# A change to a kernel

A Trainium2 kernel in raw Bass for eight cores. Each change is traced through the code before it is run; then its result is given, and at the end why.

## The inputs

From the reference program:

~~~python
D_MODEL = 1024
BATCH = 8
SEQ = 2048
DEPTH = 1
DEC_BATCH = 32
DEC_SEQ = 32
PAST_LEN = 2048
CHUNK = 64
D_MIX = D_MODEL
RET_WIDTH = D_MIX // 2
RET_HEADS = 4
RET_DK = RET_WIDTH // RET_HEADS
RET_DV = RET_WIDTH // RET_HEADS
RET_ROPE_BASE = 10000.0
ATT_WIDTH = D_MIX - RET_WIDTH
ATT_HEADS = 8
ATT_DH = ATT_WIDTH // ATT_HEADS
ATT_ROT = ATT_DH // 4
IDX_HEADS = 8
IDX_DH = 64
IDX_ROT = IDX_DH // 4
TOPK_MAX = 256
ROPE_THETA = 500000.0
Q_BLOCK = 128
D_FF = 2816
LN_EPS = 1e-5
ALPHA = (2.0 * DEPTH) ** 0.25
BETA = (8.0 * DEPTH) ** -0.25
NEG = -1e30
IN_SIZES = (RET_WIDTH, RET_WIDTH, RET_HEADS * RET_DV, RET_HEADS * RET_DV,
            ATT_WIDTH, ATT_WIDTH, ATT_WIDTH, IDX_HEADS * IDX_DH, IDX_DH, IDX_HEADS)
IN_BETA = (1.0, 1.0, BETA, 1.0, 1.0, 1.0, BETA, 1.0, 1.0, 1.0)
D_IN = sum(IN_SIZES)
F32 = jnp.float32
def setup_inputs(seed: int = 0) -> dict:
    key = jax.random.key(seed)
    ks = jax.random.split(key, 32)
    nrm = jax.random.normal
    d_in_scale = jnp.asarray(np.concatenate([np.full((s,), b, np.float32) for s, b in zip(IN_SIZES, IN_BETA)]))
    return {
        'x_prompt': nrm(ks[0], (BATCH, SEQ, D_MODEL), F32),
        'x_sample': nrm(ks[1], (DEC_BATCH, DEC_SEQ, D_MODEL), F32),
        'c_prompt': nrm(ks[2], (BATCH, D_MODEL), F32),
        'c_sample': nrm(ks[3], (DEC_BATCH, D_MODEL), F32),
        'cache_k': nrm(ks[4], (DEPTH, DEC_BATCH, PAST_LEN, ATT_HEADS, ATT_DH), F32),
        'cache_v': nrm(ks[5], (DEPTH, DEC_BATCH, PAST_LEN, ATT_HEADS, ATT_DH), F32),
        'cache_idx_k': nrm(ks[6], (DEPTH, DEC_BATCH, PAST_LEN, IDX_DH), F32),
        'state_ret': nrm(ks[7], (DEPTH, DEC_BATCH, RET_HEADS, RET_DK, RET_DV), F32),
        'w_cond': nrm(ks[8], (DEPTH, D_MODEL, 9 * D_MODEL), F32) * (0.1 * D_MODEL ** -0.5),
        'b_cond': nrm(ks[9], (DEPTH, 9 * D_MODEL), F32) * 0.01,
        'ffn1_w_gate': nrm(ks[10], (DEPTH, D_MODEL, D_FF), F32) * D_MODEL ** -0.5,
        'ffn1_w_up': nrm(ks[11], (DEPTH, D_MODEL, D_FF), F32) * D_MODEL ** -0.5,
        'ffn1_w_down': nrm(ks[12], (DEPTH, D_FF, D_MODEL), F32) * (BETA * D_FF ** -0.5),
        'ln1_g': 1.0 + 0.02 * nrm(ks[13], (DEPTH, D_MODEL), F32),
        'ln1_b': 0.02 * nrm(ks[14], (DEPTH, D_MODEL), F32),
        'w_in': nrm(ks[15], (DEPTH, D_MODEL, D_IN), F32) * (D_MODEL ** -0.5) * d_in_scale,
        'w_out': nrm(ks[16], (DEPTH, D_MIX, D_MODEL), F32) * (BETA * D_MIX ** -0.5),
        'ln2_g': 1.0 + 0.02 * nrm(ks[17], (DEPTH, D_MODEL), F32),
        'ln2_b': 0.02 * nrm(ks[18], (DEPTH, D_MODEL), F32),
        'ffn2_w_gate': nrm(ks[19], (DEPTH, D_MODEL, D_FF), F32) * D_MODEL ** -0.5,
        'ffn2_w_up': nrm(ks[20], (DEPTH, D_MODEL, D_FF), F32) * D_MODEL ** -0.5,
        'ffn2_w_down': nrm(ks[21], (DEPTH, D_FF, D_MODEL), F32) * (BETA * D_FF ** -0.5),
        'ln3_g': 1.0 + 0.02 * nrm(ks[22], (DEPTH, D_MODEL), F32),
        'ln3_b': 0.02 * nrm(ks[23], (DEPTH, D_MODEL), F32),
    }
~~~

## The kernel

This version passes the check below. Parts that the changes do not touch are left out, as marked.

~~~python
import contextlib
import itertools
import numpy as np
import concourse.bass as bass
import concourse.mybir as mybir
from concourse.bass_utils import run_bass_kernel_spmd
F32 = mybir.dt.float32
BF16 = mybir.dt.bfloat16
AF = mybir.ActivationFunctionType
ALU = mybir.AluOpType
NT = 17
D = 1024
DFF = 2816
NFC = 22
DIN = 4168
ALPHA = 2.0 ** 0.25
# ... lines 17 to 43 left out
    for kind in range(2):
# ... lines 45 to 83 left out
OUT_SHAPES = {
    "y": [NT * 128, D], "newk": [NT * 128, 512], "newv": [NT * 128, 512], "newik": [NT * 128, 64],
# ... lines 86 to 93 stand in the diff
    "p2_ld", "pa_sb", "pc_sb", "pg_ps", "pv_ps", "q_ld", "q_st", "rc_ld", "rl_r", "rl_v", "rl_x", "rp_p", "rp_v", "rr_p",
    "rr_v", "rt_a", "rt_ps", "rx_ps", "rx_sb", "s0_ld", "s0_st", "s0_v", "s0b", "s32", "sbf", "sc_ps", "sg", "silu", "sn_ld",
    "sn_st", "st0", "st1", "st2", "st3", "st_out", "stm", "th", "thr", "tp_ps", "tp_sb", "up_ps", "vaug", "vs0", "vs1",
# ... lines 97 to 102 left out
    A = {}
    for n, s in IN_SHAPES.items():
        A[n] = nc.dram_tensor(n, s, F32, kind="ExternalInput").ap()
    for n, s in CONST_SHAPES.items():
        A[n] = nc.dram_tensor("k_" + n, s, F32, kind="ExternalInput").ap()
    for n, s in OUT_SHAPES.items():
        A[n] = nc.dram_tensor(n, s, F32, kind="ExternalOutput").ap()
# ... lines 110 to 127 left out
def _emit(nc, A, es0):
    pe, act, dve, pool, sp = nc.tensor, nc.scalar, nc.vector, nc.gpsimd, nc.sync
    s = {n: es0.enter_context(nc.semaphore(n)) for n in SEM_NAMES}
    serial = itertools.count()
    def sb(es, name, shape, dt=F32):
        return es.enter_context(nc.sbuf_tensor("s%d_%s" % (next(serial), name), shape, dt))
    def ps(es, name, shape, dt=F32):
        return es.enter_context(nc.psum_tensor("p%d_%s" % (next(serial), name), shape, dt))
    identf = sb(es0, "identf", [128, 128])
    identb = sb(es0, "identb", [128, 128], BF16)
    MODT = sb(es0, "MODT", [128, 72, 5])
# ... lines 139 to 141 left out
    X2S = nc.dram_tensor("x2s_scratch", [NT * 128, D], F32).ap()
    ORS = nc.dram_tensor("ors_scratch", [NT, 128, 512], BF16).ap()
    QTS = nc.dram_tensor("qts_scratch", [NT, 128, 512], BF16).ap()
# ... lines 145 to 156 stand in the diff
        with contextlib.ExitStack() as es:
            c5 = sb(es, "c5", [5, D])
            sc = sb(es, "sc", [5, D], BF16)
            scT = sb(es, "scT", [128, 8, 5], BF16)
            bcn = sb(es, "bcn", [72, 128])
            bT = sb(es, "bT", [128, 72])
            WC = [sb(es, "WC%d" % i, [128, 8, D], BF16) for i in range(2)]
            tps = ps(es, "tps", [128, 8, 8], BF16)
            bps = ps(es, "bps", [128, 72])
# ... lines 166 to 171 left out
            def cond_pool():
                for j in range(9):
                    if j >= 2:
                        pool.wait_ge(s["c_mps"], 8 * (j - 1))
                    pool.dma_start(out=WC[j % 2][:], in_=wc_v[:, :, j * D:(j + 1) * D]).then_inc(s[wcs[j % 2]], 16)
# ... lines 177 to 198 stand in the diff
                        for kc in range(8):
                            i = pe.matmul(mps[:, j * 8 + c, :], lhsT=WC[j % 2][:, kc, c * 128:(c + 1) * 128], rhs=scT[:, kc, :],
                                          start=(kc == 0), stop=(kc == 7))
                        i.then_inc(s["c_mps"], 1)
# ... lines 203 to 209 stand in the diff
                    dve.tensor_scalar_add(out=MODT[:, j * 8:(j + 1) * 8, :], in0=MODT[:, j * 8:(j + 1) * 8, :],
                                          scalar1=1.0).then_inc(s["c_modt"], 1)
                for j in (2, 5, 8):
                    dve.tensor_scalar(out=MODT[:, j * 8:(j + 1) * 8, :], in0=MODT[:, j * 8:(j + 1) * 8, :], scalar1=1.0,
                                      scalar2={2: 0.5, 5: 1.0, 8: 0.25}[j], op0=ALU.add, op1=ALU.mult).then_inc(s["c_modt"], 1)
# ... lines 215 to 221 left out
    def post_dve(P, t, q, yps, T, st, mv):
        kind = 0 if t < 16 else 1
        if q >= 2:
            dve.wait_ge(s["x_new"], q - 1)
        for half in range(2):
# ... lines 227 to 233 left out
        for half in range(2):
# ... lines 235 to 253 left out
        sp.dma_start(out=P["LNG"][:], in_=A[lng].partition_broadcast(128)).then_inc(s["ln_ldg"], 16)
        sp.dma_start(out=P["LNB"][:], in_=A[lnb].partition_broadcast(128)).then_inc(s["ln_ldb"], 16)
    def gate_pe(k, banks, GROW, SEL):
        jg = (2, 5, 8)[k]
        for half in range(2):
# ... lines 259 to 268 left out
        for half in range(2):
# ... lines 270 to 275 left out
        P["GB"] = sb(es, "GB", [128, 2, D])
# ... lines 277 to 286 left out
            WD = sb(es, "WD", [128, NFC, D], BF16)
            WG = [sb(es, "WG%d" % i, [128, 8, 256], BF16) for i in range(2)]
            WU = [sb(es, "WU%d" % i, [128, 8, 256], BF16) for i in range(2)]
            xmT = sb(es, "xmT", [128, 8, 768], BF16)
            H = sb(es, "H", [128, NFC, 768], BF16)
# ... lines 292 to 450 left out
    def mix_stage(P, K):
        WO, kT, Vaug, ikT2, IWA = K["WO"], K["kT"], K["Vaug"], K["ikT2"], K["IW"]
        with contextlib.ExitStack() as es:
# ... lines 454 to 512 left out
            def g_done(e, name, p):
                n = gu[(name, p)]
                e.wait_ge(s[gsb[n % 2]], n // 2 + 1)
# ... lines 516 to 790 left out
            def mix_pool():
# ... lines 792 to 809 left out
                for r in range(1, NT + 2):
# ... lines 811 to 820 left out
                    if b == 8:
                        pool.wait_ge(s["s0_st"], 64)
                        pool.wait_ge(s["op_ps"], 1)
# ... lines 824 to 832 stand in the diff
                        pool.tensor_scalar(out=hve[:], in0=hmv[:, :, 1], scalar1=LN_EPS, scalar2=None, op0=ALU.add).then_inc(s["hr"], 1)
# ... lines 834 to 933 left out
    def core_stage(P, K):
        WO, kT, Vaug, ikT2, IWA = K["WO"], K["kT"], K["Vaug"], K["ikT2"], K["IW"]
        with contextlib.ExitStack() as es:
# ... lines 937 to 943 left out
            MT = sb(es, "MT", [128, 16, 128], BF16)
# ... lines 945 to 950 left out
# ... lines 951 to 957 stand in the diff
            LN = {n: sb(es, n, [128, D]) for n in ("LNG", "LNB", "LNG3", "LNB3")}
            SR = sb(es, "SR", [128, NFC * D], BF16)
# ... lines 960 to 974 stand in the diff
            G = [ps(es, "G%d" % i, [128, 512]) for i in range(2)]
# ... lines 976 to 990 left out
# ... lines 991 to 999 stand in the diff
# ... lines 1000 to 1015 left out
            class Uses:
                def __init__(self):
# ... lines 1018 to 1033 stand in the diff
                    i = pe.transpose(Gb[u.g % 2][0:128, q, 0:src.shape[0]], src, identb[0:src.shape[0], 0:src.shape[0]])
                i.then_inc(s["gg_ps"], 1)
                u.g += 1
            def g_act(u, dst, n):
                act.wait_ge(s["gg_ps"], u.g + 1)
                act.copy(out=dst, in_=Gb[u.g % 2][:, 0:n, :] if n > 1 else Gb[u.g % 2][:, 0, :]).then_inc(s[gsb[u.g % 2]], 1)
                u.g += 1
            def g_dve(u, dst, n):
                dve.wait_ge(s["gg_ps"], u.g + 1)
                dve.tensor_copy(out=dst, in_=Gb[u.g % 2][:, 0:n, :] if n > 1 else Gb[u.g % 2][:, 0, :]).then_inc(s[gsb[u.g % 2]], 1)
                u.g += 1
# ... lines 1045 to 1202 left out
                    dve.tensor_reduce(out=BS[:, 0:1], in_=MX[p % 2][:, 0:nch], axis=mybir.AxisListType.X, op=ALU.max).then_inc(s["bq"], 1)
                    dve.tensor_reduce(out=BS[:, 1:2], in_=x[:, 0:320], axis=mybir.AxisListType.X, op=ALU.min).then_inc(s["bq"], 1)
                    dve.wait_ge(s["bq"], b + 2)
                    dve.tensor_tensor(out=BS[:, 2:3], in0=BS[:, 0:1], in1=BS[:, 1:2], op=ALU.subtract).then_inc(s["bq"], 1)
# ... lines 1207 to 1209 left out
                    dve.tensor_scalar(out=HK[:], in0=POW2[:], scalar1=BS[:, 2:3], scalar2=None, op0=ALU.mult).then_inc(s["bq"], 1)
                    dve.wait_ge(s["bq"], b + 4)
                    dve.tensor_tensor(out=BS[:, 3:4], in0=BS[:, 1:2], in1=HK[:, 0:1], op=ALU.add).then_inc(s["bq"], 1)
# ... lines 1213 to 1222 left out
                            dve.tensor_tensor(out=BS[:, 7:8], in0=BS[:, 3:4], in1=HK[:, it + 1:it + 2], op=ALU.subtract).then_inc(s["bq"], 1)
# ... lines 1224 to 1341 left out
            def s2m_act(p, u):
# ... lines 1343 to 1355 left out
                    return
# ... lines 1357 to 1366 stand in the diff
                t = SEQ[p]
                units, m0 = steps_of(t), u.m
                for step in range(len(units) + 3):
                    if step < len(units):
# ... lines 1371 to 1376 left out
                        act.activation(out=ev, in_=wv, func=AF.Exp, scale=0.125).then_inc(s["w_sb"], 1)
# ... lines 1378 to 1380 left out
                u.s2_w[p] = u.w
# ... lines 1382 to 1388 stand in the diff
                            g_dve(u, MTs[:, j0:j0 + 4, :], 4)
# ... lines 1390 to 1393 left out
                    u.mt[p] = u.g
# ... lines 1395 to 1407 stand in the diff
                    g_done(dve, n)
# ... lines 1409 to 1429 left out
                        dve.tensor_tensor(out=ev, in0=ev, in1=bc(MT[:, j:j + nk, :], 2, [128, nk, 4, 128]), op=ALU.mult).then_inc(s["mk"], 1)
# ... lines 1431 to 1522 left out
            def s2s_act(b, u):
                for n5 in range(5):
                    nk = 4 if n5 < 4 else 1
                    kv = 4 * b + n5
                    if nk == 4:
                        for k in range(4):
                            if k % 2 == 0:
                                if kv >= 2:
                                    act.wait_ge(s["w_ps"], u.kq[kv - 2])
                                g_act(u, kTs[kv % 2][:, k, :, :], 4)
                            else:
                                u.g += 1
                            yield
                    u.kq[kv if nk == 4 else -1] = u.w + 1
                    if nk == 4:
# ... lines 1538 to 1543 left out
                    act.activation(out=ev, in_=wv, func=AF.Exp, scale=0.125).then_inc(s["w_sb"], 1)
                    u.m += 1
                    u.w += 1
                    yield
                yield
                act.wait_ge(s["gg_ps"], u.g + 1)
                act.copy(out=OTs[:, :, 32 * b:32 * b + 32].rearrange("p (h i) q -> p i h q", h=2),
                         in_=Gb[u.g % 2][:, 0:2, 0:64].rearrange("p i (h q) -> p i h q", h=2)).then_inc(s[gsb[u.g % 2]], 1)
                u.g += 1
                u.ots[b] = u.g
                yield
            def s2s_dve(b, u):
# ... lines 1556 to 1563 left out
                late = None
                for n5 in range(5):
                    nk = 4 if n5 < 4 else 1
                    kv = 4 * b + n5
                    if nk == 4:
                        for k in range(4):
                            if k == 0 and late:
                                mask(*late)
                                late = None
# ... lines 1573 to 1640 left out
            def rb_pe(p, u):
# ... lines 1642 to 1656 left out
                for half in range(2):
                    g_free(u)
                    for c in range(8):
                        lhs = OR[:, c, :] if c < 4 else (OTs if p == 0 else OT)[:, c - 4, :]
# ... lines 1661 to 1666 stand in the diff
                yield
                yield
                for half in range(2):
                    pe.wait_ge(s["rl_x"], 4 * k + 4)
                    g_free(u)
                    for q in range(4):
                        kc = 4 * half + q
# ... lines 1674 to 1678 left out
                u.rb += 1
                yield
            def rb_dve(p, u):
# ... lines 1682 to 1718 stand in the diff
                u.rb += 1
                yield
            def rb_pool(p, u):
                k = u.rb
                m = mv[k % 2]
                if p:
                    u.g += 1
# ... lines 1726 to 1739 stand in the diff
                yield
# ... lines 1741 to 1757 left out
            def rb_act(p, u):
                k = u.rb
                late_act(u)
                if p:
                    if k:
                        act.wait_ge(s["gg_ps"], u.yl)
                    g_act(u, OT[:], 4)
                    u.ot[p] = u.g
# ... lines 1766 to 1776 stand in the diff
                    late_act(u)
                    if half == 0 and k:
                        act.wait_ge(s["xm_st"], 16 * k)
                    act.wait_ge(s["gg_ps"], u.g + 1)
                    for q in range(4):
                        kc = 4 * half + q
                        for (m, c0, c1) in seq_cols(SEQ[p]):
                            i = act.activation(out=XMo[:, kc, c0:c1], in_=G[u.g % 2][:, q * 128 + c0:q * 128 + c1], func=AF.Identity,
                                               scale=MODT[:, 56 + kc, m:m + 1], bias=MODT[:, 48 + kc, m:m + 1])
# ... lines 1786 to 1791 left out
            def rb_sp(p, u):
# ... lines 1793 to 1818 left out
                g_done(sp, u.g - 1)
                g_done(sp, u.g - 2)
                sp.dma_start(out=XMS[t], in_=XMo[:].rearrange("p a b -> p (a b)")).then_inc(s["xm_st"], 16)
# ... lines 1822 to 1836 stand in the diff
                return 7.0 * k[0] + 3.2 * k[1] + (19000 if k[1] > 256 else 0) + 7.6 * k[2] + 3000
            FSTEPS, done = [], 0
            for r in range(NT + 3):
# ... lines 1840 to 1842 left out
                else:
# ... lines 1844 to 1976 stand in the diff
                    pool.wait_ge(s["f_r"], 2 * q + 2)
                    pool.tensor_scalar(out=m[:, 3:4], in0=m[:, 0:1], scalar1=m[:, 2:3], scalar2=-1.0,
                                       op0=ALU.mult, op1=ALU.mult).then_inc(s["f_x"], 1)
                    pool.wait_ge(s["f_x"], 4 * q + 1)
                    pool.tensor_scalar(out=x[:], in0=x[:], scalar1=m[:, 2:3], scalar2=m[:, 3:4], op0=ALU.mult, op1=ALU.add).then_inc(s["f_x"], 1)
                    pool.wait_ge(s["f_x"], 4 * q + 2)
                    pool.tensor_tensor(out=x[:], in0=x[:], in1=LN["LNG3"][:], op=ALU.mult).then_inc(s["f_x"], 1)
                    pool.wait_ge(s["f_x"], 4 * q + 3)
                    pool.tensor_tensor(out=x[:], in0=x[:], in1=LN["LNB3"][:], op=ALU.add).then_inc(s["f_x"], 1)
                wd_v = A["f2d"].rearrange("(c p) n -> p c n", p=128)
                pool.wait_ge(s["gg_ps"], u.g)
# ... lines 1988 to 2004 stand in the diff
                    yield
            def ff_sp(u):
# ... lines 2007 to 2016 left out
                def store_y(q):
                    t = tile_of(q)
                    sp.wait_ge(s["f_x"], 4 * q + 4)
                    sp.dma_start(out=A["y"][t * 128:(t + 1) * 128, :], in_=XF[q % 2][:]).then_inc(s[fys[q % 2]], 16)
                    if q + 2 < NT:
# ... lines 2022 to 2057 stand in the diff
                for _ in range(4):
# ... lines 2059 to 2242 left out
~~~

## The check

Each version is built for the chip and then run in the instruction-level simulator with its race detector on. The run must end, and the outputs must be finite and agree with the reference within bounds. A version can fail by a data race, a semaphore race, a deadlock, NaN or inf, wrong values, a read of memory that it has not written, or a refusal by the build. The simulator fills memory that was never written with NaN and refuses most reads of bytes that still belong to an earlier tile.

## Change 1, to the kernel above

~~~diff
--- before.py
+++ after.py
@@ -86,8 +86,8 @@
     "stp": [4, 128, 128], "sts": [4, 4, 128, 128],
 }
 SEM_NAMES = (
-    "ac_ld", "bis", "bq", "c_bc", "c_bps", "c_bt", "c_c5", "c_eps", "c_idb", "c_idf", "c_ld", "c_modt", "c_mps", "c_sct",
-    "c_silu", "c_tps", "c_wc0", "c_wc1", "ci_ld0", "ci_ld1", "cn_ld", "dg_ps", "diag", "f_r", "f_v", "f_x", "fin", "fs",
+    "ac_ld", "bis", "bq", "c_bc", "c_bps", "c_c5", "c_eps", "c_idf", "c_ld", "c_modt", "c_mps", "c_act",
+    "c_tps", "c_wc0", "c_wc1", "ci_ld0", "ci_ld1", "cn_ld", "dg_ps", "diag", "f_r", "f_v", "f_x", "fin", "fs", "ge_fr0", "ge_fr1", "ge_m",
     "fs_st", "ga_sb", "gb_ps", "gb_sb", "gbl", "gbs", "gc_sb", "gg_ps", "gr_ps", "gr_sb", "gu_a", "gu_b", "h", "hn", "hr",
     "hr_c", "i_sb", "iq_ld0", "iq_ld1", "iq_st", "ks0", "ks1", "ks2", "ln_g", "ln_ldb", "ln_ldg", "ln_nm", "ln_r", "ln_v",
     "mk", "mnew", "neg", "nk_st0", "nk_st1", "nv_st", "on", "ones", "ones2", "op_ps", "or_ld", "or_st0", "or_st1", "orb",
@@ -145,12 +145,12 @@
     IQS = nc.dram_tensor("iqs_scratch", [NT, 128, 512], BF16).ap()
     XMS = nc.dram_tensor("xms_scratch", [NT, 128, D], BF16).ap()
     GBS = nc.dram_tensor("gbs_scratch", [128, D], F32).ap()
-    FGS = nc.dram_tensor("fgs_scratch", [11, 128, 4096], BF16).ap()
+    FGS = nc.dram_tensor("fgs_scratch", [22, 128, 2048], BF16).ap()
     SNS = nc.dram_tensor("sns_scratch", [128, 1160], BF16).ap()
     sp.dma_start(out=identf[:], in_=A["ident_f"]).then_inc(s["c_idf"], 16)
     sp.dma_start(out=ROWM[:], in_=A["rowm"]).then_inc(s["c_ld"], 16)
     act.wait_ge(s["c_idf"], 16)
-    act.copy(out=identb[:], in_=identf[:]).then_inc(s["c_idb"], 1)
+    act.copy(out=identb[:], in_=identf[:]).then_inc(s["c_act"], 1)
     pool.memset(mhalf[:], -0.5).then_inc(s["c_eps"], 1)
     pool.wait_ge(s["c_eps"], 1)
     def cond_stage():
@@ -177,22 +177,22 @@
                 pool.wait_ge(s["c_modt"], 7)
             def cond_act():
                 act.wait_ge(s["c_c5"], 16)
-                act.activation(out=sc[:], in_=c5[:], func=AF.Silu).then_inc(s["c_silu"], 1)
+                act.activation(out=sc[:], in_=c5[:], func=AF.Silu).then_inc(s["c_act"], 1)
                 act.wait_ge(s["c_tps"], 1)
-                act.copy(out=scT[:], in_=tps[:, :, 0:5]).then_inc(s["c_sct"], 1)
+                act.copy(out=scT[:], in_=tps[:, :, 0:5]).then_inc(s["c_act"], 1)
                 act.wait_ge(s["c_bps"], 1)
-                act.copy(out=bT[:], in_=bps[:]).then_inc(s["c_bt"], 1)
+                act.copy(out=bT[:], in_=bps[:]).then_inc(s["c_act"], 1)
                 act.wait_ge(s["c_modt"], 7)
             def cond_pe():
-                pe.wait_ge(s["c_idb"], 1)
-                pe.wait_ge(s["c_silu"], 1)
+                pe.wait_ge(s["c_act"], 1)
+                pe.wait_ge(s["c_act"], 2)
                 for kc in range(8):
                     i = pe.transpose(tps[:, kc, 0:5], sc[:, kc * 128:(kc + 1) * 128], identb[0:5, 0:5])
                 i.then_inc(s["c_tps"], 1)
                 pe.wait_ge(s["c_idf"], 16)
                 pe.wait_ge(s["c_bc"], 16)
                 pe.transpose(bps[:], bcn[:], identf[0:72, 0:72]).then_inc(s["c_bps"], 1)
-                pe.wait_ge(s["c_sct"], 1)
+                pe.wait_ge(s["c_act"], 3)
                 for j in range(9):
                     pe.wait_ge(s[wcs[j % 2]], 16 * (j // 2 + 1))
                     for c in range(8):
@@ -203,7 +203,7 @@
                 pe.wait_ge(s["c_modt"], 7)
             def cond_dve():
                 dve.wait_ge(s["c_mps"], 72)
-                dve.wait_ge(s["c_bt"], 1)
+                dve.wait_ge(s["c_act"], 4)
                 dve.tensor_tensor(out=MODT[:], in0=mps[:], in1=bc(bT[:], 2, [128, 72, 5]), op=ALU.add).then_inc(s["c_modt"], 1)
                 dve.wait_ge(s["c_modt"], 1)
                 for j in (1, 4, 7):
@@ -824,9 +824,10 @@
                         pool.dma_start(out=WO[:], in_=A["w_out"].rearrange("(kc p) n -> p kc n", p=128)).then_inc(s["wo"], 16)
                     if 2 <= b < 13:
                         for i, w in enumerate(("f2g", "f2u")):
-                            pool.dma_start(out=FGS[b - 2][:, 2048 * i:2048 * (i + 1)].rearrange("p (kc n) -> p kc n", kc=8),
-                                           in_=A[w].rearrange("(kc p) n -> p kc n", p=128)[:, :, 256 * (b - 2):256 * (b - 1)]
-                                           ).then_inc(s["fs_st"], 16)
+                            for h2 in range(2):
+                                pool.dma_start(out=FGS[2 * b - 4 + h2][:, 1024 * i:1024 * (i + 1)].rearrange("p (kc n) -> p kc n", kc=8),
+                                               in_=A[w].rearrange("(kc p) n -> p kc n", p=128)[:, :, 256 * (b - 2) + 128 * h2:256 * (b - 2) + 128 * (h2 + 1)]
+                                               ).then_inc(s["fs_st"], 16)
                     if 0 <= c < NT:
                         pool.wait_ge(s["hn"], 8 * c + 8)
                         pool.wait_ge(s["hr"], 2 * c) if c else None
@@ -951,7 +952,7 @@
             OT = sb(es, "OT", [128, 4, 128], BF16)
             OR = sb(es, "OR", [128, 4, 128], BF16)
             XR = sb(es, "XR", [128, D])
-            T = sb(es, "Tr", [128, 512])
+            GE = [sb(es, "GE%d" % i, [128, 512]) for i in range(2)]
             st = sb(es, "st", [128, 2, 6])
             mv = [sb(es, "mv%d" % i, [128, 5]) for i in range(2)]
             GB = sb(es, "GB", [128, 3, D])
@@ -960,15 +961,15 @@
             WD = SR[:, :].rearrange("p (c n) -> p c n", c=NFC)
             HB = sb(es, "HB", [128, NFC * 256], BF16)
             H = HB[:, :].rearrange("p (c n) -> p c n", c=NFC)
-            WGU = [sb(es, "WGU%d" % i, [128, 2, 8, 256], BF16) for i in range(2)]
-            WB = WGU[0][:].rearrange("p a b n -> p (a b n)")
+            WGU = sb(es, "WGU", [128, 3, 2, 8, 128], BF16)
+            WB = WGU[:].rearrange("p s a b n -> p (s a b n)")
             MTs = WB[:, 0:2176].rearrange("p (k n) -> p k n", n=128)
             Mnew, OTs = WB[:, 2176:2304], WB[:, 2304:2816].rearrange("p (i n) -> p i n", i=4)
             OATs = WB[0:64, 2816:3072].rearrange("p (i n) -> p i n", i=4)
             xmT = sb(es, "xmT", [128, 2, 8, 128], BF16)
             XMo = sb(es, "XMo", [128, 8, 128], BF16)
             SELc = XMo[:].rearrange("p a b -> p (a b)").bitcast(F32)[0:5, 0:256].rearrange("p (a n) -> p a n", a=2)
-            S = sb(es, "S", [128, 256])
+            S = [sb(es, "S%d" % i, [128, 256]) for i in range(2)]
             XF = [sb(es, "XF%d" % i, [128, D]) for i in range(2)]
             fst = sb(es, "fst", [128, 2, 6])
             fmv = [sb(es, "fmv%d" % i, [128, 5]) for i in range(2)]
@@ -991,9 +992,9 @@
             GROW = I[0][0:5, 0:D]
             GB1 = I[1][:, 0:D]
             iql = ("iq_ld0", "iq_ld1")
-            xfl, fys, fws, fds = ("x_ld0", "x_ld1"), ("st0", "st1"), ("st2", "st3"), ("wd0", "wd1", "wd2", "wd3")
-            X0, Y0, W0, D0 = (80, 64), (80, 64), (64, 64), 16
-            gsb, kss, vss = ("ga_sb", "gc_sb"), ("ks0", "ks1", "ks2"), ("vs0", "vs1", "vs2")
+            xfl, fys, fws, fds = ("x_ld0", "x_ld1"), ("st0", "st1"), ("st2", "st3", "x_ld2"), ("wd0", "wd1", "wd2", "wd3")
+            X0, Y0, W0, D0 = (80, 64), (80, 64), (64, 64, 64), 16
+            gsb, gef, kss, vss = ("ga_sb", "gc_sb"), ("ge_fr0", "ge_fr1"), ("ks0", "ks1", "ks2"), ("vs0", "vs1", "vs2")
             xrl, x2s = ("xr_ld0", "xr_ld1"), ("x2_st0", "x2_st1")
             def keys_of(t):
                 return 2080 if t == 16 else 128 * (t + 1)
@@ -1018,16 +1019,19 @@
                     self.g = self.w = self.v = self.m = self.passes = self.rb = 0
                     self.s1s_w, self.s2_w, self.mt, self.ot, self.y = {}, {}, {}, {}, {}
                     self.loads = None
-                    self.gu, self.fd, self.rbx, self.t_last, self.late = {}, {}, {}, None, None
+                    self.gu, self.fd, self.rbx, self.late, self.late2 = {}, {}, {}, None, []
+                    self.e = self.gm = 0
+                    self.gk, self.eu = {}, {}
                     self.ks, self.kq, self.vv, self.ots, self.rbg, self.fin = {}, {}, {}, {}, {}, {}
             def g_done(e, n):
                 e.wait_ge(s[gsb[n % 2]], n // 2 + 1)
             def g_free(u):
                 if u.g >= 2:
                     pe.wait_ge(s[gsb[u.g % 2]], u.g // 2)
-            def t_free(u):
-                if u.t_last:
-                    dve.wait_ge(s[u.t_last[0]], u.t_last[1])
+                if u.g - 2 in u.gk:
+                    pe.wait_ge(s["th"], u.gk[u.g - 2])
+            def e_done(e, n):
+                e.wait_ge(s[gef[n % 2]], n // 2 + 1)
             def g_pe(u, blocks):
                 g_free(u)
                 for q, src in enumerate(blocks):
@@ -1357,10 +1361,7 @@
                 act.wait_ge(s["mk"], u.m) if u.m else None
                 for j0 in range(0, t + 1, 4):
                     nb = min(4, t + 1 - j0)
-                    if j0 % 8:
-                        u.g += 1
-                    else:
-                        g_act(u, MT[:, j0:j0 + nb, :] if nb > 1 else MT[:, j0, :], nb)
+                    g_act(u, MT[:, j0:j0 + nb, :] if nb > 1 else MT[:, j0, :], nb)
                     yield
                 u.mt[p] = u.g
             def s2_act(p, u):
@@ -1382,7 +1383,6 @@
                 yield
             def s2m_dve(p, u):
                 t = SEQ[p]
-                late_dve(u)
                 if t == 16:
                     for j0 in range(0, 16, 4):
                         if j0 % 8:
@@ -1395,13 +1395,8 @@
                     yield
                     u.s2_w[p] = u.w
                     return
-                dve.wait_ge(s["mk"], u.m) if u.m else None
                 for j0 in range(0, t + 1, 4):
-                    nb = min(4, t + 1 - j0)
-                    if j0 % 8:
-                        g_dve(u, MT[:, j0:j0 + nb, :] if nb > 1 else MT[:, j0, :], nb)
-                    else:
-                        u.g += 1
+                    u.g += 1
                     yield
                 u.mt[p] = u.g
                 for n in range(u.mt[p] - (t + 4) // 4, u.mt[p]):
@@ -1661,6 +1656,7 @@
                         i = pe.matmul(G[u.g % 2][:, :], lhsT=lhs, rhs=WO[:, c, half * 512:(half + 1) * 512], start=(c == 0), stop=(c == 7))
                     i.then_inc(s["gg_ps"], 1)
                     u.g += 1
+                    u.e += 1
                     yield
                 u.y[p] = u.g
                 yield
@@ -1682,37 +1678,31 @@
                 k = u.rb
                 kd = 1 if p == 0 else 0
                 m = mv[k % 2]
-                late_dve(u)
                 if p:
                     u.g += 1
                     u.ot[p] = u.g
                 yield
-                dve.wait_ge(s[xrl[k % 2]], 16 * (k // 2 + 1))
+                es_ = []
                 for half in range(2):
-                    hs = slice(half * 512, (half + 1) * 512)
-                    late_dve(u)
-                    t_free(u)
-                    dve.wait_ge(s["gg_ps"], u.g + 1)
-                    dve.tensor_tensor(out=T[:], in0=G[u.g % 2][:, :], in1=GB[:, kd, hs], op=ALU.mult).then_inc(s[gsb[u.g % 2]], 1)
-                    g_done(dve, u.g)
-                    dve.scalar_tensor_tensor(out=XR[:, hs], in0=XR[:, hs], scalar=ALPHA, in1=T[:],
-                                             op0=ALU.mult, op1=ALU.add).then_inc(s["rl_v"], 1)
-                    u.t_last = ("rl_v", 5 * k + half + 1)
+                    late_dve(u, u.e - 2)
+                    u.late2.append(("rb", k, half, kd, u.g, u.e))
+                    es_.append(u.e)
                     u.g += 1
+                    u.e += 1
                     yield
                 u.y[p] = u.g
                 yield
+                late_dve(u, u.e)
                 for half in range(2):
-                    dve.wait_ge(s["rl_v"], 5 * k + 2)
+                    e_done(dve, es_[half])
                     dve.bn_stats(out=st[:, half, :], in_=XR[:, half * 512:(half + 1) * 512]).then_inc(s["rl_v"], 1)
-                dve.wait_ge(s["rl_v"], 5 * k + 4)
+                dve.wait_ge(s["rl_v"], 3 * k + 2)
                 if k >= 2:
                     dve.wait_ge(s["rl_x"], 4 * (k - 1))
                 dve.bn_aggr(out=m[:, 0:2], in_=st[:].rearrange("p a b -> p (a b)")).then_inc(s["rl_v"], 1)
                 yield
                 yield
                 for half in range(2):
-                    late_dve(u)
                     u.g += 1
                     yield
                 u.rbx[k] = u.g
@@ -1726,14 +1716,17 @@
                     u.ot[p] = u.g
                 yield
                 for half in range(2):
+                    late_pool(u)
                     u.g += 1
+                    u.e += 1
                     yield
                 u.y[p] = u.g
+                late_pool(u)
                 if k == 0:
                     pool.wait_ge(s["ln_ldg"], 48)
                     pool.wait_ge(s["ln_ldb"], 48)
                 yield
-                pool.wait_ge(s["rl_v"], 5 * k + 5)
+                pool.wait_ge(s["rl_v"], 3 * k + 3)
                 pool.tensor_scalar(out=m[:, 4:5], in0=m[:, 1:2], scalar1=LN_EPS, scalar2=None, op0=ALU.add).then_inc(s["rl_r"], 1)
                 pool.wait_ge(s["rl_r"], 2 * k + 1)
                 pool.tensor_tensor(out=m[:, 2:3], in0=m[:, 4:5], in1=MHALF, op=ALU.pow).then_inc(s["rl_r"], 1)
@@ -1766,11 +1759,14 @@
                 yield
                 for half in range(2):
                     late_act(u)
+                    u.late = ("copy", u.g, u.e, 512)
                     u.g += 1
+                    u.e += 1
                     yield
                 u.yl = u.g
                 u.y[p] = u.g
                 yield
+                late_act(u)
                 yield
                 yield
                 for half in range(2):
@@ -1822,15 +1818,16 @@
                 u.rb += 1
                 yield
             RBO = [p for r in range(NT + 3) for p in ([r - 3] if 1 <= r - 3 < NT else []) + ([0] if r - 3 == SAMPLE_RB else [])]
+            LAG = 2
             BLOCKS = [list(range(i, min(i + 2, NT))) for i in range(0, NT, 2)]
             def tile_of(q):
                 return SEQ[RBO[q]]
-            ends = list(itertools.accumulate(NFC + 4 * len(b) for b in BLOCKS))
+            ends = list(itertools.accumulate(NFC + LAG + 4 * len(b) for b in BLOCKS))
             left_in = [(SAMPLE_RB if p == 0 else p) + 3 for p in RBO]
             def most_steps(r):
                 if r <= max(left_in[0], left_in[1], SAMPLE_RB + 3):
                     return 0
-                lim = [ends[q // 2 - 1] - 9 for q in range(2, NT) if left_in[q] >= r]
+                lim = [ends[q // 2 - 1] - LAG - 9 for q in range(2, NT) if left_in[q] >= r]
                 return min(lim + [ends[-1] + 4])
             def weight(r):
                 k = [keys_of(SEQ[p]) if 0 <= p < NT else 0 for p in (r, r - 1, r - 2)]
@@ -1844,133 +1841,170 @@
                     n = 0
                 FSTEPS.append(n)
                 done += n
+            def h_done(u, j, c):
+                for par in range(2):
+                    es_ = [u.eu[(j, x)] for x in range(c + 1) if u.eu[(j, x)] % 2 == par]
+                    if es_:
+                        e_done(pe, es_[-1])
             def ff_pe(u):
                 fw = 0
                 for j, blk in enumerate(BLOCKS):
                     nt = 128 * len(blk)
                     for c in range(NFC):
-                        slot = (fw // 2) % 2
-                        if c % 2 == 0:
-                            pe.wait_ge(s[fws[slot]], W0[slot] + 16 * (fw // 4 + 1))
+                        slot = fw % 3
+                        pe.wait_ge(s[fws[slot]], W0[slot] + 16 * (fw // 3 + 1))
                         if c == 0:
                             pe.wait_ge(s["xm_ld"], 16 * (blk[-1] + 1))
                         g_free(u)
                         for part in range(2):
                             for kc in range(8):
                                 i = pe.matmul(G[u.g % 2][:, 256 * part:256 * part + nt].rearrange("p (l n) -> p l n", n=128),
-                                              lhsT=WGU[slot][:, part, kc, (c % 2) * 128:(c % 2 + 1) * 128], rhs=xmT[:, 0:len(blk), kc, :],
+                                              lhsT=WGU[:, slot, part, kc, :], rhs=xmT[:, 0:len(blk), kc, :],
                                               start=(kc == 0), stop=(kc == 7))
                         i.then_inc(s["gg_ps"], 1)
+                        fw += 1
+                        u.gk[u.g] = fw
+                        u.eu[(j, c)] = u.e
                         u.g += 1
+                        u.e += 1
                         u.gu[(j, c)] = u.g
-                        fw += 1
+                        yield
+                    for _ in range(LAG):
                         yield
                     for li, q in enumerate(blk):
-                        for half in range(2):
-                            yield
+                        for q4 in range(4):
                             g_free(u)
                             for c in range(NFC):
-                                if li == 0 and half == 0:
+                                if li == 0 and q4 == 0:
                                     if c in (0, 20, 21):
-                                        g_done(pe, u.gu[(j, max(c, 19))] - 1)
+                                        h_done(u, j, max(c, 19))
                                     if j == 0 and c in (0, 6, 12, 17):
                                         pe.wait_ge(s[fds[(0, 6, 12, 17).index(c)]], D0 + 16)
-                                i = pe.matmul(G[u.g % 2][:, :], lhsT=H[:, c, li * 128:(li + 1) * 128], rhs=WD[:, c, half * 512:(half + 1) * 512],
+                                i = pe.matmul(G[u.g % 2][:, 0:256], lhsT=H[:, c, li * 128:(li + 1) * 128], rhs=WD[:, c, q4 * 256:(q4 + 1) * 256],
                                               start=(c == 0), stop=(c == NFC - 1))
                             i.then_inc(s["gg_ps"], 1)
                             u.g += 1
-                            u.fd[(q, half)] = u.g
+                            u.e += 1
+                            u.fd[(q, q4)] = u.g
                             yield
                 for _ in range(4):
                     yield
             def late_act(u):
                 if u.late:
-                    j, c, n, nt = u.late
+                    kind, n, e, w = u.late
                     u.late = None
+                    g, o = G[n % 2], GE[e % 2]
                     act.wait_ge(s["gg_ps"], n + 1)
-                    if j + c:
-                        g_done(act, u.gu[(j, c - 1) if c else (j - 1, NFC - 1)] - 1)
-                    act.activation(out=S[:, 0:nt], in_=G[n % 2][:, 0:nt], func=AF.Tanh, scale=0.5).then_inc(s["th"], 1)
-            def late_dve(u):
-                if u.late and u.late[0] == "down":
-                    q, half, n = u.late[1:]
+                    if kind == "copy":
+                        if e >= 2:
+                            e_done(act, e - 2)
+                        act.copy(out=o[:, 0:w], in_=g[:, 0:w]).then_inc(s[gsb[n % 2]], 1)
+                    else:
+                        k = kind
+                        if k >= 2:
+                            act.wait_ge(s["fs"], 2 * (k - 1))
+                        act.activation(out=S[k % 2][:, 0:w], in_=g[:, 0:w], func=AF.Tanh, scale=0.5).then_inc(s["th"], 1)
+                        if e >= 2:
+                            e_done(act, e - 2)
+                        act.copy(out=o[:].rearrange("p (a n) -> p a n", a=2)[:, :, 0:w],
+                                 in_=g[:].rearrange("p (a n) -> p a n", a=2)[:, :, 0:w]).then_inc(s[gsb[n % 2]], 1)
+            def late_dve(u, upto):
+                while u.late2 and u.late2[0][-1] <= upto:
+                    kind, q, part, kd, n, e = u.late2.pop(0)
+                    w = 512 if kind == "rb" else 256
+                    hs = slice(part * w, (part + 1) * w)
+                    g_done(dve, n)
+                    if kind == "ff" and kd == 1:
+                        dve.wait_ge(s["gbl"], 16)
+                    dve.tensor_tensor(out=GE[e % 2][:, 0:w], in0=GE[e % 2][:, 0:w], in1=GB[:, kd, hs], op=ALU.mult).then_inc(s["ge_m"], 1)
+                    u.gm += 1
+                    dve.wait_ge(s["ge_m"], u.gm)
+                    if kind == "rb":
+                        x = XR
+                        if part == 0:
+                            dve.wait_ge(s[xrl[q % 2]], 16 * (q // 2 + 1))
+                    else:
+                        x = XF[q % 2]
+                        if part == 0:
+                            dve.wait_ge(s[xfl[q % 2]], X0[q % 2] + 16 * (q // 2 + 1))
+                    dve.scalar_tensor_tensor(out=x[:, hs], in0=x[:, hs], scalar=ALPHA, in1=GE[e % 2][:, 0:w],
+                                             op0=ALU.mult, op1=ALU.add).then_inc(s[gef[e % 2]], 1)
+            def late_pool(u):
+                if u.late:
+                    j, c, n, e, w = u.late
                     u.late = None
-                    kd = 1 if tile_of(q) == 16 else 2
-                    hs = slice(half * 512, (half + 1) * 512)
-                    dve.wait_ge(s["gg_ps"], n + 1)
-                    t_free(u)
-                    dve.tensor_tensor(out=T[:], in0=G[n % 2][:, :], in1=GB[:, kd, hs], op=ALU.mult).then_inc(s[gsb[n % 2]], 1)
-                    g_done(dve, n)
-                    if half == 0:
-                        dve.wait_ge(s[xfl[q % 2]], X0[q % 2] + 16 * (q // 2 + 1))
-                    dve.scalar_tensor_tensor(out=XF[q % 2][:, hs], in0=XF[q % 2][:, hs], scalar=ALPHA, in1=T[:],
-                                             op0=ALU.mult, op1=ALU.add).then_inc(s["f_v"], 1)
-                    u.t_last = ("f_v", 5 * q + half + 1)
-                elif u.late:
-                    j, c, n, nt = u.late
-                    u.late = None
-                    g, k = G[n % 2], NFC * j + c
+                    k, g, up = NFC * j + c, GE[e % 2][:, 0:w], GE[e % 2][:, 256:256 + w]
+                    g_done(pool, n)
+                    pool.tensor_tensor(out=up, in0=g, in1=up, op=ALU.mult).then_inc(s["fs"], 1)
+                    pool.wait_ge(s["th"], k + 1)
+                    pool.wait_ge(s["fs"], 2 * k + 1)
+                    pool.tensor_tensor(out=g, in0=S[k % 2][:, 0:w], in1=up, op=ALU.mult).then_inc(s["fs"], 1)
                     if c == 0 and j:
-                        dve.wait_ge(s["gg_ps"], u.fd[(BLOCKS[j - 1][-1], 1)])
-                    dve.wait_ge(s["th"], k + 1)
-                    dve.scalar_tensor_tensor(out=S[:, 0:nt], in0=S[:, 0:nt], scalar=1.0, in1=g[:, 0:nt],
-                                             op0=ALU.add, op1=ALU.mult).then_inc(s["fs"], 1)
-                    dve.wait_ge(s["fs"], k + 1)
-                    dve.tensor_tensor(out=H[:, c, 0:nt], in0=S[:, 0:nt], in1=g[:, 256:256 + nt], op=ALU.mult).then_inc(s[gsb[n % 2]], 1)
+                        pool.wait_ge(s["gg_ps"], u.fd[(BLOCKS[j - 1][-1], 3)])
+                    pool.wait_ge(s["fs"], 2 * k + 2)
+                    pool.tensor_tensor(out=H[:, c, 0:w], in0=g, in1=up, op=ALU.add).then_inc(s[gef[e % 2]], 1)
             def ff_act(u):
                 for j, blk in enumerate(BLOCKS):
                     nt = 128 * len(blk)
                     for c in range(NFC):
                         late_act(u)
-                        u.late = (j, c, u.g, nt)
+                        u.late = (NFC * j + c, u.g, u.e, nt)
                         u.g += 1
+                        u.e += 1
                         u.gu[(j, c)] = u.g
                         yield
+                    for _ in range(LAG):
+                        late_act(u)
+                        yield
                     for q in blk:
-                        for half in range(2):
+                        for q4 in range(4):
                             late_act(u)
+                            u.late = ("copy", u.g, u.e, 256)
+                            u.g += 1
+                            u.e += 1
                             yield
-                            u.g += 1
-                            yield
+                late_act(u)
                 for _ in range(4):
                     yield
             def ff_dve(u):
                 def stats(q):
                     for half in range(2):
-                        dve.wait_ge(s["f_v"], 5 * q + 2)
+                        e_done(dve, u.eu[(q, 2 * half)])
+                        e_done(dve, u.eu[(q, 2 * half + 1)])
                         dve.bn_stats(out=fst[:, half, :], in_=XF[q % 2][:, half * 512:(half + 1) * 512]).then_inc(s["f_v"], 1)
-                    dve.wait_ge(s["f_v"], 5 * q + 4)
+                    dve.wait_ge(s["f_v"], 3 * q + 2)
                     if q >= 2:
                         dve.wait_ge(s["f_x"], 4 * (q - 1))
                     dve.bn_aggr(out=fmv[q % 2][:, 0:2], in_=fst[:].rearrange("p a b -> p (a b)")).then_inc(s["f_v"], 1)
                 for j, blk in enumerate(BLOCKS):
-                    nt = 128 * len(blk)
                     for c in range(NFC):
-                        late_dve(u)
+                        late_dve(u, u.e - 2)
                         if j and c == 1:
                             stats(blk[0] - 1)
-                        u.late = (j, c, u.g, nt)
                         u.g += 1
+                        u.e += 1
                         u.gu[(j, c)] = u.g
                         yield
+                    for _ in range(LAG):
+                        yield
                     for li, q in enumerate(blk):
-                        for half in range(2):
-                            late_dve(u)
+                        for q4 in range(4):
+                            late_dve(u, u.e - 2)
+                            if li == 1 and q4 == 1:
+                                stats(blk[0])
+                            u.late2.append(("ff", q, q4, 1 if tile_of(q) == 16 else 2, u.g, u.e))
+                            u.eu[(q, q4)] = u.e
+                            u.g += 1
+                            u.e += 1
                             yield
-                            if li == 1 and half == 0:
-                                stats(blk[0])
-                            u.late = ("down", q, half, u.g)
-                            u.g += 1
-                            u.fd[(q, half)] = u.g
-                            yield
-                late_dve(u)
+                late_dve(u, u.e)
                 stats(NT - 1)
                 for _ in range(4):
                     yield
             def ff_pool(u):
                 def normed(q):
                     m, x = fmv[q % 2], XF[q % 2]
-                    pool.wait_ge(s["f_v"], 5 * q + 5)
+                    pool.wait_ge(s["f_v"], 3 * q + 3)
                     pool.tensor_scalar(out=m[:, 4:5], in0=m[:, 1:2], scalar1=LN_EPS, scalar2=None, op0=ALU.add).then_inc(s["f_r"], 1)
                     pool.wait_ge(s["f_r"], 2 * q + 1)
                     pool.tensor_tensor(out=m[:, 2:3], in0=m[:, 4:5], in1=MHALF, op=ALU.pow).then_inc(s["f_r"], 1)
@@ -1988,17 +2022,25 @@
                 for i, (a, b) in enumerate(((0, 6), (6, 12), (12, 17), (17, 22))):
                     pool.dma_start(out=WD[:, a:b, :], in_=wd_v[:, a:b, :]).then_inc(s[fds[i]], 16)
                 for j, blk in enumerate(BLOCKS):
+                    nt = 128 * len(blk)
                     for c in range(NFC):
+                        late_pool(u)
                         if j and c == 2:
                             normed(blk[0] - 1)
+                        u.late = (j, c, u.g, u.e, nt)
                         u.g += 1
+                        u.e += 1
+                        yield
+                    for _ in range(LAG):
+                        late_pool(u)
                         yield
                     for li, q in enumerate(blk):
-                        for half in range(2):
-                            yield
-                            if li == 1 and half == 0:
+                        for q4 in range(4):
+                            if li == 1 and q4 == 2:
                                 normed(blk[0])
                             u.g += 1
+                            u.e += 1
+                            u.fd[(q, q4)] = u.g
                             yield
                 normed(NT - 1)
                 for _ in range(4):
@@ -2022,36 +2064,36 @@
                         sp.wait_ge(s[fys[q % 2]], Y0[q % 2] + 16 * (q // 2 + 1))
                         load_x(q + 2)
                 def load_w(n):
-                    if n >= 2:
-                        j, c = (n - 2) // 11, 2 * ((n - 2) % 11) + 1
-                        sp.wait_ge(s["gg_ps"], u.gu[(j, c)])
-                    if n < 11 * len(BLOCKS):
-                        sp.dma_start(out=WGU[n % 2][:].rearrange("p a b n -> p (a b n)"), in_=FGS[n % 11]).then_inc(s[fws[n % 2]], 16)
+                    if n >= 3:
+                        sp.wait_ge(s["gg_ps"], u.gu[((n - 3) // NFC, (n - 3) % NFC)])
+                    if n < NFC * len(BLOCKS):
+                        sp.dma_start(out=WGU[:, n % 3, :, :, :].rearrange("p a b n -> p (a b n)"), in_=FGS[n % NFC]).then_inc(s[fws[n % 3]], 16)
                 sp.wait_ge(s["gg_ps"], u.g)
-                sp.wait_ge(s["rl_v"], 5 * u.rb)
-                sp.wait_ge(s["fs_st"], 16 * 22)
+                sp.wait_ge(s["rl_v"], 3 * u.rb)
+                sp.wait_ge(s["fs_st"], 16 * 44)
                 sp.dma_start(out=GB[:, 1, :], in_=GBS[:, :]).then_inc(s["gbl"], 16)
                 load_m(0)
                 load_w(0)
                 load_w(1)
+                load_w(2)
                 load_x(0)
                 load_x(1)
                 for j, blk in enumerate(BLOCKS):
                     for c in range(NFC):
+                        if j and c == 1:
+                            store_y(blk[0] - 2)
                         if j and c == 5:
                             store_y(blk[0] - 1)
                         u.g += 1
                         u.gu[(j, c)] = u.g
-                        if c % 2 and 11 * j + c // 2 + 2 < 11 * len(BLOCKS):
-                            load_w(11 * j + c // 2 + 2)
+                        load_w(NFC * j + c + 3)
                         yield
                     if j + 1 < len(BLOCKS):
                         load_m(j + 1)
+                    for _ in range(LAG):
+                        yield
                     for li, q in enumerate(blk):
-                        for half in range(2):
-                            yield
-                            if li == 1 and half == 1:
-                                store_y(blk[0])
+                        for q4 in range(4):
                             u.g += 1
                             yield
                 store_y(NT - 1)
~~~

### Trace

1. Hunks in the diff's order.
   - Semaphore list: `c_bt`, `c_idb`, `c_sct`, `c_silu` go; `c_act`, `ge_fr0`, `ge_fr1`, `ge_m` come.
   - `FGS` becomes 22 slabs of 2048.
   - `cond_*`: four semaphores become counts 1 to 4 of `c_act`.
   - `mix_pool`: four FGS DMAs per `b` instead of two.
   - Core buffers: `T` goes; `GE[2]`, `S[2]` come; `WGU` is one tile with three slots; `fws` gains `x_ld2`.
   - `Uses`/`g_free`: new counters `e`, `gm`, `gk`, `eu`; PE also waits `th`.
   - `s2m_*`: ACT does all MT copies when t<16.
   - `rb_*`: ACT copies G to GE, DVE works from GE, `rl_v` goes 5 to 3 per tile.
   - `ff_*`: Pool forms H, down parts become 256 wide, `LAG` is 2, and stores and loads move.

2. `c_act`: ACT increments at identb, silu, scT, bT. The Trainium skill says ScalarE is strict FIFO, so 1, 2, 3, 4 name those writes. PE waits 1, 2, then 3; DVE waits 4. The third follows `c_tps`, which PE raises after waiting only for 2, so there is no cycle. One engine increments, so each value has one meaning.

3. FGS: b runs 2..12, giving 11*2*2 = 44 DMAs, and `16 * 44` matches. At b=12, h2=1 the slab is 21 and the columns are 2688..2815. Inside a slab, part i starts at 1024*i with kc by 128, which is the order (a b n) of a `WGU` slot. PE reads `WGU[:, slot, part, kc, :]`. Correct.

4. Weight slots: `load_w(n)` waits for step n-3, then writes slot n%3; PE waits `64 + 16*(fw//3+1)`. For n=3 the wait is `gu[(0,0)]`, set just before the call in that trip. For n=197 the wait is (8,18), and n=198..200 only wait. One DMA per semaphore is in flight. Does `x_ld2` exist with base 64? Its declaration and earlier uses are left out. Seventeen tiles over four semaphores give 80, 64, 64, 64, which fits the shown bases `X0=(80,64)` and old `W0=(64,64)` for `st2`, `st3`. That makes 64 consistent, though not proven by a printed line.

5. WB: MTs through OATs end at 3072 of 6144 elements, in slots 0 and 1. The loads into both follow `sp.wait_ge(s["gg_ps"], u.g)`, as did the old load covering the whole of `WGU[0]`. Space: GE adds 2048 bytes, S adds 1024, WGU drops 4096; the total shrinks.

6. GE reuse. Each e has one ACT copy and one release: Pool's H add, or DVE's scalar_tensor_tensor. ACT waits `e_done(act, e - 2)`. Could the two engines' releases on one parity swap? Release e+2 needs the copy of e+2 through `g_done`, and that copy waited for release e, so they are ordered. rb_pe, rb_act, rb_dve, rb_pool and all four ff generators advance `u.e` at the same places; SP never uses it.

7. G reuse: PE waits `gsb` for slot n-2, and `th` if it was an up step. `gk` holds k+1, the tanh count for step k. ACT reads G for tanh and then for the copy. The DVE no longer reads these G results, and GpSimd touches only SBUF: GE, S, H. No PSUM operand reaches it.

8. Pool arithmetic at step k: up=g*up (fs 2k+1), g=tanh*up (fs 2k+2), H=g+up. That equals (1+tanh)*g*up, the old value. Waits separate the three. ACT rewrites S[k%2] after fs >= 2(k-1), meaning step k-2's second multiply. For k=2 that is 2, correct. With nt=128 in the last block, ACT copies columns 0..127 and 256..383, the ones Pool reads.

9. H: at c=0, j>0 Pool waits for `fd[(last,3)]` before the first overwrite; later c follow it in Pool's queue. PE's `h_done` for 19 takes the last e of each parity among c<=19, then repeats for 20 and 21. Interleaved rb steps change e but `eu` records the real one. Pool emits c=21 in the first LAG step, before PE's down step.

10. Deadlock by deferral. At down step e DVE has emitted through e-2; ACT's copy of e needs exactly e-2. At the end of a segment E-1 and E stay pending, while ACT needs only E-3 and E-2, so PE's G slots come free. Pool with E pending had emitted E-1; rb's first half calls `late_pool` before anything needs E. For tanh k, Pool's k-2 is emitted at its step k-1. Removing `late_dve` from `s2m_dve` therefore leaves no cycle. ACT's flush at the start of `s2m_act` is in lines left out; the old deferred tanh needed one there too.

11. `stats`: for blk[0] at li=1, q4=1, u.e is E0+5, so parts through E0+3 are emitted. For the second tile at c=1, u.e is E+2, so all are emitted. Pool's `normed` comes one step later each time. The last tile has `late_dve(u, u.e)` first. Counts 3q+2 and 3q+3 match two bn_stats and one bn_aggr.

12. Lost wait: bn_stats no longer waits for the earlier `f_v` or `rl_v`, so is `fst` overwritten while bn_aggr reads it? Between the two, DVE emits later multiplies and waits on `ge_m`. The Trainium skill's VectorE queue is strict FIFO, so that later completion follows bn_aggr. For `st`, the reload of the one `XR` must also follow Pool's work on tile k-1, which waited `rl_v` 3k. Ordered in both.

13. `late_dve` loads: `xrl` and `xfl` are awaited at part 0. `GB[:,1]` is awaited by `gbl`. SP overwrites it only after `rl_v` 3*u.rb, and the sample rb's reads precede its bn_stats. `ge_m` counts follow DVE emission order.

14. SP stores: blk[0]-2 at c=1 and blk[0]-1 at c=5 cover q=0..15, then 16. `normed` is issued before either, and at c=5 weights through step 7 are already requested, so Pool, DVE and PE can reach what SP awaits. `load_x(q+2)` precedes the down steps that use it. Step totals NFC+LAG+4*len agree in all five generators, and `most_steps` subtracts LAG for `load_m`, which now sits LAG+8 before the block end.

15. `s2m`: ACT's copies wait `mk` at u.m, which guards MT's last readers; DVE then waits `g_done` for each group before reading. Whether a left-out line still names `rl_v` by fives, `T` or a removed semaphore is not visible; all printed uses were converted.

16. Weighing: no printed line yields a fault. The riskiest new access is ACT's copy into `GE[e % 2]`, shared by Pool and DVE consumers; `e_done(act, e - 2)` closes it. What remains is the `x_ld2` base and unseen users. The forecast is a pass.

Verdict before the run: it passes the check (chance of passing: 80 in 100).

### Result

The version deadlocked.

~~~text
DeadlockException: Deadlock detected!
simulate(): machine quiescent with 5 timeline(s) still parked — deadlock:
  Core 0: PE waits for ACT, ACT waits for PE.
  Core 0: PE is stuck at I-13074 (EventSemaphore, just before kernel.py:1038): ga_sb (Sem129) is 43 and must be >= 44. ACT I-23059 (TensorCopy, kernel.py:1043) would add 1, but comes 1 instruction after I-23058, where ACT is stuck; 196 more instructions would add to it.
  Core 0: ACT is stuck at I-23058 (EventSemaphore, just before kernel.py:1043): gg_ps (Sem135) is 88 and must be >= 89. PE I-13078 (Matmult, kernel.py:1038) would add 1, but comes 4 instructions after I-13074, where PE is stuck; 390 more instructions would add to it.
  Core 0: SP is stuck at I-31749 (EventSemaphore, just before kernel.py:1809): rl_x (Sem181) is 4 and must be >= 8. PL I-29874 (TensorScalarPtr, kernel.py:1735) would add 1, but comes 12 instructions after I-29862, where PL is stuck; 63 more instructions would add to it.
  Core 0: PL is stuck at I-29862 (EventSemaphore, just before kernel.py:1730): rl_v (Sem180) is 3 and must be >= 6. DVE I-26556 (BNStats, kernel.py:1698) would add 1, but comes 33 instructions after I-26523, where DVE is stuck; 47 more instructions would add to it.
  Core 0: DVE is stuck at I-26523 (EventSemaphore, just before kernel.py:1047): gg_ps (Sem135) is 88 and must be >= 90. PE I-13078 (Matmult, kernel.py:1038) would add 1, but comes 4 instructions after I-13074, where PE is stuck; 390 more instructions would add to it.
~~~

## Trying a fix

The wait of PE for `ga_sb` 44 is `g_free` at step 88: step 86 is not released. ACT already stands in `g_act` of step 88, waiting for `gg_ps` 89, so its queue holds the copy out of `G` for 86 behind 88. DVE's 90 (step 89), Pool's `rl_v` 6 and SP's `rl_x` 8 follow from that; the last two name tile k=1, before any feed-forward step. Only the changed `rb_act` defers then: it stores `("copy", u.g, u.e, 512)` and yields; after half 1 its next part yields without `late_act`. Another stage, likely the sample tile's attention, takes the steps between. Step 10 of the trace missed these. The copy has to enter ACT's queue ahead of the wait for step 88; its own part is early enough. A flush inside `g_act` would miss steps that DVE copies, so `rb_act` calls `late_act` at once, for both halves.

~~~diff
--- before.py
+++ after.py
@@ -1761,4 +1761,5 @@
                     late_act(u)
                     u.late = ("copy", u.g, u.e, 512)
+                    late_act(u)
                     u.g += 1
                     u.e += 1
~~~

Each half's copy now precedes all ACT work of later steps, as DVE's read of `G` did before the change. It waits for `e - 2`, which `late_dve(u, u.e - 2)` or `late_pool` emits by the same part, so no new cycle appears. Counts and space stay. The feed-forward deferral keeps its old flush points, one of them likely in a left-out line. The base of `x_ld2`, and races that the deadlock hid, remain the risk. Chance of passing: 68 in 100.

The patched version passed the check.

The run confirms that queueing each rb copy in its own part ends the deadlock; the patched version was not run on a chip. It cures the order and loosens no wait, but gives up the deferral of rb's copies on ACT; GE, the late DVE work and the feed-forward deferral stay. That the sample tile's attention took the steps between, and that the feed-forward is flushed in a left-out line, were guesses; which half held step 86 is not printed.

## Why change 1 failed

An in-order engine must not queue a wait that depends on a bank's release ahead of that release. Here `g_free` ties use n+2 of `G` to the release of use n. The rule comes from the code and the message; ScalarE is strict FIFO in the Trainium skill, so a chip would hang too (not run). Before the change DVE read rb's `G` within the half's own part, so rb left nothing pending.

The trace in hindsight. The forecast was wrong at step 10. It followed pending DVE and Pool work and concluded "so PE's G slots come free", yet the pending ACT copy is what frees `G`. It took a flush in `s2m_act` for granted but did not visit the printed `g_act` and `s2s_act`, which show none at their copies, nor the part of `rb_act` that yields without one. Step 16's "no printed line yields a fault" is false for the same reason.

`most_steps` returns 0 up to at least `SAMPLE_RB + 3`, so the old feed-forward deferral had not met the sample tile's steps. The change brought a deferral into rounds that had none.

Steps 2 and 12 infer the order of completion from a strict FIFO queue. The passing check reports no race there; the chip is not settled by that.

To carry over. When a change defers a buffer's release to an in-order engine across a `yield`, check every block that can run in between for a wait on that engine that needs the deferred release. Start with shared helpers such as `g_act`.
